# A change to a kernel

A Trainium2 kernel in Tile for eight cores. Each change is traced through the code before it is run; then its result is given, and at the end why.

## The reference

~~~python
import math
import jax, jax.numpy as jnp
from jax import lax
import numpy as np
D_MODEL = 2048
BATCH = 1
SEQ = 256
DEPTH = 1
CHUNK = 64
Q_BLOCK = 128
MIX_WIDTH = D_MODEL
MLA_HEADS = 8
MLA_Q_RANK = 512
MLA_KV_RANK = 256
MLA_NOPE_DIM = 128
MLA_ROPE_DIM = 64
MLA_V_DIM = 128
FOX_HEADS = 8
FOX_HEAD_DIM = 128
D_FF = 5632
MACARON_WEIGHT = 0.5
ROPE_THETA = 10000.0
EPS = 1e-6
N_MOD = 9
FOX_WIDTH = FOX_HEADS * FOX_HEAD_DIM
IN_SIZES = (MLA_Q_RANK, MLA_KV_RANK, MLA_ROPE_DIM, FOX_WIDTH, FOX_WIDTH, FOX_WIDTH, FOX_HEADS)
IN_WIDTH = sum(IN_SIZES)
IN_OFFSETS = tuple(int(v) for v in np.cumsum(IN_SIZES)[:-1])
kernel_name = "hybrid_mla_fox_macaron_adaln_block"
def rmsnorm(x, g):
    xf = x.astype(jnp.float32)
    xf = xf * lax.rsqrt(jnp.mean(xf * xf, axis=-1, keepdims=True) + EPS)
    return xf.astype(x.dtype) * g
def modulate(h, shift, scale):
    return h * (1 + scale[:, None, :]) + shift[:, None, :]
def swiglu(h, w_gate, w_up, w_down):
    return (jax.nn.silu(h @ w_gate) * (h @ w_up)) @ w_down
def rotary(x, pos):
    half = x.shape[-1] // 2
    inv = ROPE_THETA ** (-jnp.arange(half, dtype=jnp.float32) / half)
    ang = pos.astype(jnp.float32)[:, None] * inv[None, :]
    cos = jnp.cos(ang)[None, :, None, :].astype(x.dtype)
    sin = jnp.sin(ang)[None, :, None, :].astype(x.dtype)
    x1, x2 = x[..., :half], x[..., half:]
    return jnp.concatenate([x1 * cos - x2 * sin, x1 * sin + x2 * cos], axis=-1)
def blocked_attention(q, k, v, scale, logit_fn):
    S = q.shape[1]
    outs = []
    for i in range(S // Q_BLOCK):
        q0 = i * Q_BLOCK
        kv_len = q0 + Q_BLOCK
        s = jnp.einsum('bqhd,bkhd->bhqk', q[:, q0:kv_len], k[:, :kv_len]).astype(jnp.float32) * scale
        p = jax.nn.softmax(logit_fn(s, q0, kv_len), axis=-1)
        outs.append(jnp.einsum('bhqk,bkhd->bqhd', p.astype(v.dtype), v[:, :kv_len]))
    return jnp.concatenate(outs, axis=1)
def chunk_causal_logits(s, q0, kv_len):
    t = q0 + jnp.arange(Q_BLOCK)
    src = jnp.arange(kv_len)
    mask = (src[None, :] // CHUNK) <= (t[:, None] // CHUNK)
    return jnp.where(mask[None, None], s, -jnp.inf)
def hybrid_mixer(h, pos, w_in, b_forget, g_q_a, w_uq, g_kv_a, w_ukv, w_o):
    B, S, _ = h.shape
    proj = h @ w_in
    q_a, kv_a, k_pe, fq, fk, fv, f_logit = jnp.split(proj, IN_OFFSETS, axis=-1)
    q = (rmsnorm(q_a, g_q_a) @ w_uq).reshape(B, S, MLA_HEADS, MLA_NOPE_DIM + MLA_ROPE_DIM)
    kv = (rmsnorm(kv_a, g_kv_a) @ w_ukv).reshape(B, S, MLA_HEADS, MLA_NOPE_DIM + MLA_V_DIM)
    k_nope, v_mla = kv[..., :MLA_NOPE_DIM], kv[..., MLA_NOPE_DIM:]
    q_mla = jnp.concatenate([q[..., :MLA_NOPE_DIM], rotary(q[..., MLA_NOPE_DIM:], pos)], axis=-1)
    k_rope = rotary(k_pe[:, :, None, :], pos)
    k_mla = jnp.concatenate(
        [k_nope, jnp.broadcast_to(k_rope, (B, S, MLA_HEADS, MLA_ROPE_DIM))], axis=-1)
    o_mla = blocked_attention(q_mla, k_mla, v_mla,
                              1.0 / math.sqrt(MLA_NOPE_DIM + MLA_ROPE_DIM), chunk_causal_logits)
    log_f = jax.nn.log_sigmoid((f_logit + b_forget).astype(jnp.float32))
    cum = jnp.cumsum(log_f, axis=1).transpose(0, 2, 1)
    def fox_logits(s, q0, kv_len):
        bias = cum[:, :, q0:kv_len, None] - cum[:, :, None, :kv_len]
        t = q0 + jnp.arange(Q_BLOCK)
        mask = jnp.arange(kv_len)[None, :] <= t[:, None]
        return jnp.where(mask[None, None], s + bias, -jnp.inf)
    o_fox = blocked_attention(fq.reshape(B, S, FOX_HEADS, FOX_HEAD_DIM),
                              fk.reshape(B, S, FOX_HEADS, FOX_HEAD_DIM),
                              fv.reshape(B, S, FOX_HEADS, FOX_HEAD_DIM),
                              1.0 / math.sqrt(FOX_HEAD_DIM), fox_logits)
    o = jnp.concatenate([o_mla.reshape(B, S, MLA_HEADS * MLA_V_DIM),
                         o_fox.reshape(B, S, FOX_WIDTH)], axis=-1)
    return o @ w_o
def setup_float32(seed: int = 0) -> dict:
    key = jax.random.key(0)
    ks = jax.random.split(key, 32)
    f32 = jnp.float32
    L, D = DEPTH, D_MODEL
    def w(k, shape, fan_in, mult=1.0):
        return jax.random.normal(k, shape, f32) * (mult * fan_in ** -0.5)
    def gain(k, dim):
        return 1.0 + 0.05 * jax.random.normal(k, (L, dim), f32)
    return {
        "x": jax.random.normal(ks[0], (BATCH, SEQ, D), f32),
        "c": jax.random.normal(ks[1], (BATCH, D), f32),
        "w_ada": w(ks[2], (L, D, N_MOD * D), D, 0.5),
        "b_ada": 0.02 * jax.random.normal(ks[3], (L, N_MOD * D), f32),
        "g_ffn1_pre": gain(ks[4], D),
        "g_ffn1_post": gain(ks[5], D),
        "w1_gate": w(ks[6], (L, D, D_FF), D),
        "w1_up": w(ks[7], (L, D, D_FF), D),
        "w1_down": w(ks[8], (L, D_FF, D), D_FF),
        "g_mix_pre": gain(ks[9], D),
        "g_mix_post": gain(ks[10], D),
        "w_in": w(ks[11], (L, D, IN_WIDTH), D),
        "b_forget": jax.random.uniform(ks[12], (L, FOX_HEADS), f32, 1.0, 4.0),
        "g_q_a": gain(ks[13], MLA_Q_RANK),
        "w_uq": w(ks[14], (L, MLA_Q_RANK, MLA_HEADS * (MLA_NOPE_DIM + MLA_ROPE_DIM)), MLA_Q_RANK),
        "g_kv_a": gain(ks[15], MLA_KV_RANK),
        "w_ukv": w(ks[16], (L, MLA_KV_RANK, MLA_HEADS * (MLA_NOPE_DIM + MLA_V_DIM)), MLA_KV_RANK),
        "w_o": w(ks[17], (L, MIX_WIDTH, D), MIX_WIDTH),
        "g_ffn2_pre": gain(ks[18], D),
        "g_ffn2_post": gain(ks[19], D),
        "w2_gate": w(ks[20], (L, D, D_FF), D),
        "w2_up": w(ks[21], (L, D, D_FF), D),
        "w2_down": w(ks[22], (L, D_FF, D), D_FF),
    }
def reference_float32(x, c, w_ada, b_ada, g_ffn1_pre, g_ffn1_post, w1_gate, w1_up, w1_down,
              g_mix_pre, g_mix_post, w_in, b_forget, g_q_a, w_uq, g_kv_a, w_ukv, w_o,
              g_ffn2_pre, g_ffn2_post, w2_gate, w2_up, w2_down):
    pos = jnp.arange(x.shape[1])
    cond = jax.nn.silu(c)
    for l in range(DEPTH):
        mod = cond @ w_ada[l] + b_ada[l]
        sh1, sc1, gt1, sh2, sc2, gt2, sh3, sc3, gt3 = jnp.split(mod, N_MOD, axis=-1)
        h = modulate(rmsnorm(x, g_ffn1_pre[l]), sh1, sc1)
        y = rmsnorm(swiglu(h, w1_gate[l], w1_up[l], w1_down[l]), g_ffn1_post[l])
        x = x + MACARON_WEIGHT * gt1[:, None, :] * y
        h = modulate(rmsnorm(x, g_mix_pre[l]), sh2, sc2)
        y = hybrid_mixer(h, pos, w_in[l], b_forget[l], g_q_a[l], w_uq[l], g_kv_a[l], w_ukv[l], w_o[l])
        x = x + gt2[:, None, :] * rmsnorm(y, g_mix_post[l])
        h = modulate(rmsnorm(x, g_ffn2_pre[l]), sh3, sc3)
        y = rmsnorm(swiglu(h, w2_gate[l], w2_up[l], w2_down[l]), g_ffn2_post[l])
        x = x + MACARON_WEIGHT * gt3[:, None, :] * y
    return x
_drawn_inputs = setup_float32
def setup_float32(seed=0):
    import zlib
    import numpy as np
    out = dict(_drawn_inputs(seed))
    spreads = {}
    factors = {'g_ffn1_pre': 5.306,
     'g_ffn1_post': 6.992,
     'g_mix_pre': 3.447,
     'g_mix_post': 3.882,
     'g_q_a': 8.0,
     'g_kv_a': 6.447,
     'g_ffn2_pre': 5.647,
     'g_ffn2_post': 8.0}
    for name, (base, spread) in spreads.items():
        noise = np.random.default_rng([zlib.crc32(name.encode()), seed]).standard_normal(out[name].shape)
        drawn = base * np.exp(spread * noise) if base else spread * noise
        out[name] = __import__('jax').numpy.asarray(drawn.astype(out[name].dtype))
    for name, factor in factors.items():
        out[name] = (out[name] * factor).astype(out[name].dtype)
    return out
def setup_inputs():
    return {k: jnp.asarray(v).astype(jnp.bfloat16) for k, v in setup_float32(0).items()}
def reference(**inputs):
    out = reference_float32(**{k: v.astype(jnp.float32) for k, v in inputs.items()})
    return jax.tree.map(lambda v: v.astype(jnp.bfloat16), out)
~~~

## The kernel

This version passes the check below. Parts that the changes do not touch are left out, as marked.

~~~python
import math
import numpy as np
import ml_dtypes
import concourse.bass as bass
from concourse import mybir
F32 = mybir.dt.float32
BF = mybir.dt.bfloat16
FH = mybir.dt.float16
AF = mybir.ActivationFunctionType
OP = mybir.AluOpType
AX = mybir.AxisListType
P = 128
D = 2048
KD = 16
NF = 6
EPS = 1e-6
AHEAD = 2.35
NEG = -1e30
def input_shard_spec():
    a = ("core_a", "core_b", "hbm")
    spec = {}
    for n in ("w1_gate", "w1_up", "w2_gate", "w2_up"):
        spec[n] = (None, None, a)
    for n in ("w1_down", "w2_down"):
        spec[n] = (None, a, None)
    return spec
# ... lines 27 to 44 left out
def _sel():
    e = np.zeros((104, P))
    for i in range(64):
        e[40 + i, i] = 1.0
        e[40 + (i + 32) % 64, 64 + i] = 1.0
    return e.astype(np.float16)
def kernel(tc, ins, outs):
    nc = tc.nc
    out = outs[0]
    G = [list(range(8))]
# ... lines 55 to 58 left out
    with contextlib.ExitStack() as st:
# ... lines 60 to 62 left out
        w1p = st.enter_context(tc.sbuf_pool(name="w1p", bufs=1))
        pg = st.enter_context(tc.psum_pool(name="pg", bufs=3))
        py = st.enter_context(tc.psum_pool(name="py", bufs=2))
        ps = st.enter_context(tc.psum_pool(name="ps", bufs=3))
        def T(shape, dt, name):
            return sb.tile(shape, dt, name=name, tag=name)
        def W(shape, dt, name):
            return wk.tile(shape, dt, name=name, tag=name)
        def V(shape, dt, name):
            return w1p.tile(shape, dt, name=name, tag=name)
        nc.scalar.preload_act_table_set("natural_log_exp_and_others")
        epst = T([P, 1], F32, "epst")
        nc.vector.memset(epst[:], EPS)
        def rsqrt(o, i, scale):
            nc.scalar.activation(o, i, AF.Ln, bias=epst[:], scale=scale)
            nc.scalar.activation(o, o, AF.Exp, scale=-0.5)
        def silu_mul(o, g, u, n):
            e = W([P, P], F32, "sg")
            nc.scalar.activation(e[0:n, :], g, AF.Exp, scale=-1.0)
            nc.scalar.activation(e[0:n, :], e[0:n, :], AF.Ln, bias=1.0)
            nc.scalar.activation(e[0:n, :], e[0:n, :], AF.Exp, scale=-1.0)
            nc.vector.tensor_mul(e[0:n, :], e[0:n, :], g)
            nc.vector.tensor_mul(o, e[0:n, :], u)
        st.enter_context(tc.manual_schedule(engines={mybir.EngineType.PE, mybir.EngineType.SP, mybir.EngineType.DVE, mybir.EngineType.Activation, mybir.EngineType.Pool}))
        yrecv = [[T([P, 8, 256], FH, f"yrecv{i}{a}") for a in range(2)] for i in range(2)]
        hall = [[T([P, 8, 256], FH, f"hall{i}{a}") for a in range(2)] for i in range(2)]
        vsets = [[0, 1], [2, 4], [3], [5], [7, 6], [8]]
        modall = [T([P, 8, len(v) * 2], F32, f"modall{i}") for i, v in enumerate(vsets)]
        latall = [T([104, 8, P], FH, f"latall{a}") for a in range(2)]
        wf = T([P, 8, 16], BF, "wf")
        shared = [t[:] for l in (*yrecv, *hall) for t in l] + [t[:] for t in (*modall[:5], *latall, wf)]
        nsem = 5 + 8 + 4 + 2 + 1
        ccst = st.enter_context(contextlib.ExitStack())
        cc = ccst.enter_context(tc.collective(replica_groups=G, shared_outs=shared, sems=nsem))
        semi = iter(cc.sems)
        def gather(dst, src, pattern):
            s = next(semi)
            i = cc.remote_dma_broadcast_einops(dst, src, remote_sem=s, repeat=pattern)
            cc.wait_inc(s, i, acquire=[dst])
# ... lines 102 to 104 left out
        def load(dst, src):
# ... lines 106 to 109 left out
            for j, t in reversed(heavy):
                if acc >= AHEAD:
                    tc.add_manual_dep(i.ins, j.ins.name,
# ... lines 113 to 115 left out
            for gi in gates:
                tc.add_manual_dep(i.ins, gi.name, mybir.DependencyInfo(mybir.DependencyClass.Sync, mybir.DependencyReason.DATA), reason="gate")
            gates.clear()
            heavy.append((i, us))
            if tiny and len(heavy) > 16:
                tiny.pop(0)()
# ... lines 122 to 124 left out
        ident = cb[:, 0:P]
        identh_t = T([P, P], FH, "identh")
        nc.vector.tensor_copy(out=identh_t[:], in_=ident)
        identh = identh_t[:]
# ... lines 129 to 132 left out
        onesb = onesb_t[:]
        o256 = T([P, P], BF, "o256")
        nc.vector.memset(o256[:], 1.0 / 256)
        o512 = T([P, P], BF, "o512")
        nc.vector.memset(o512[:], 1.0 / 512)
        onesf_t = T([P, P], F32, "onesf")
        nc.vector.memset(onesf_t[:], 1.0)
# ... lines 140 to 147 left out
        x_tok = [wk.tile([P, D], BF, name="xtok", tag="big4") for a in range(2)]
# ... lines 149 to 154 left out
        def load_ada(j):
            tt = []
            for h in range(2):
                t = wad.tile([P, 8, 256], BF, name="wada", tag="wada")
                tt.append(t)
                for e in range(2):
                    r0 = h * 1024 + e * 512
                    src = ins["w_ada"][0, r0:r0 + 512, bass.ds(pid * 256 + j * D, 256)]
                    load(t[:, e * 4:(e + 1) * 4, :], src.rearrange("(k p) c -> p k c", p=P))
            return tt
# ... lines 165 to 169 left out
        nc.gpsimd.memset(wd[64:128, 2, :], 0.0)
        hT = [T([P, 6, P], FH, f"hT{a}") for a in range(2)]
        for a in range(2):
            nc.gpsimd.memset(hT[a][64:128, 2, :], 0.0)
        def load_gu(pre, nm, c0, n, t, off, kp):
            src = ins[f"{pre}_{nm}"][0, :, c0:c0 + n].rearrange("(k p) c -> p k c", p=P)
            for k in range(0, KD, kp):
                load(t[:, k:k + kp, off:off + n], src[:, k:k + kp, :])
        def load_d(pre, g):
            c = slice(g * 512, (g + 1) * 512)
            src = ins[f"{pre}_down"]
            load(wd[:, 0:2, c], src[0, 0:256, c].rearrange("(f p) c -> p f c", p=P))
            load(wd[0:64, 2, c], src[0, 256:320, c])
            load(wd[:, 3:5, c], src[0, 320:576, c].rearrange("(f p) c -> p f c", p=P))
            load(wd[:, 5, c], src[0, 576:704, c])
        def load_ffn(pre, ada=()):
            for pt in (("gate", 0, 320, wA, 0, 4), ("up", 0, 256, wB, 0, 4), ("up", 256, 448, wA, 320, 2), ("gate", 320, 384, wB, 256, 2)):
                load_gu(pre, *pt)
            for g in range(4):
                load_d(pre, g)
            for j in ada:
                wa[j] = load_ada(j)
# ... lines 192 to 197 left out
        cf = T([P, 2 * P], F32, "cf")
        sel = T([104, P], FH, "sel")
        sel_d = nc.inline_tensor(_sel(), name="seld")
        wfv = ins["w_in"][0, bass.ds(pid * 256, 256), 3904:3912].rearrange("(k p) c -> p k c", p=P)
        for d_, s_ in ((wfo[:], wfv), (bf_[0:1, 0:1], ins["b_forget"][0:1, bass.ds(pid, 1)]),
                       (glr[0:4, :], gq[0, 0:416].rearrange("(s p) -> s p", p=104)), (glr[4:5, 0:96], gq[0:1, 416:512]),
                       (glr[4:5, 96:104], gkv[0:1, 0:8]), (glr[5:7, :], gkv[0, 8:216].rearrange("(s p) -> s p", p=104)),
                       (glr[7:8, 0:40], gkv[0:1, 216:256]), (cf[:], cf_d[:, :]), (sel[:], sel_d[:, :])):
            tiny.append(lambda d_=d_, s_=s_: nc.sync.dma_start(out=d_, in_=s_))
        pT_ps = ps.tile([P, 112], BF, name="pT_ps", tag="ps")
        nc.tensor.transpose(pT_ps[:, 0:16], par[0:16, :], ident[0:16, 0:16])
        cond = T([P, 16], FH, "cond")
        ce = T([P, 16], F32, "ce")
        nc.scalar.activation(ce[:], pT_ps[:, 0:16], AF.Exp, scale=-1.0)
        nc.vector.tensor_scalar(out=ce[:], in0=ce[:], scalar1=1.0, scalar2=None, op0=OP.add)
        nc.vector.reciprocal(out=ce[:], in_=ce[:])
        nc.vector.tensor_mul(cond[:], ce[:], pT_ps[:, 0:16])
        pT2 = ps.tile([P, 112], BF, name="pT2", tag="ps")
# ... lines 216 to 219 left out
        def load_bias():
            bT = ps.tile([P, 2, 10], BF, name="bT", tag="ps")
            for c in range(2):
                nc.tensor.transpose(bT[:, c, 0:9], bown[:, c, :], ident[0:9, 0:9])
            nc.vector.tensor_copy(out=badaT[:].rearrange("p j c -> p c j"), in_=bT[:, :, 0:9])
        rope2 = cf[:, :]
        modown = {}
        def modvec(j):
            i = [i for i, v in enumerate(vsets) if j in v][0]
            if i not in modown:
                modown[i] = W([P, 2 * len(vsets[i])], F32, f"modown{i}")
            n = vsets[i].index(j)
            pm = ps.tile([P, 2], F32, name="pm", tag="ps")
            for c in range(2):
                for k in range(KD):
                    nc.tensor.matmul(pm[:, c:c + 1], lhsT=wa[j][k // 8][:, k % 8, c * P:(c + 1) * P],
                                     rhs=cond[:, k:k + 1], start=(k == 0), stop=(k == KD - 1))
            if j == 0:
                load_bias()
            nc.vector.tensor_add(modown[i][:, 2 * n:2 * n + 2], pm[:], badaT[:, j, :])
        def modsend(i):
            gather(modall[i][:], modown[i][:], "R p f -> S p R f")
        def mods(i):
            for j in vsets[i]:
                modvec(j)
            modsend(i)
        def mvec(j):
            for i, vs in enumerate(vsets):
                if j in vs:
                    n = vs.index(j)
                    return modall[i][:, :, 2 * n:2 * n + 2]
        def gain(i):
            return gains[:, i, :].rearrange("p (r c) -> p r c", c=2)
        def make_B(j_sc, gi, name):
            t = T([P, 8, 2], F32, name)
            nc.vector.scalar_tensor_tensor(out=t[:], in0=mvec(j_sc), scalar=1.0, in1=gain(gi), op0=OP.add, op1=OP.mult)
            return t[:].rearrange("p r c -> p (r c)")
        def make_A(j, gi, wgt, name):
            t = T([P, 8, 2], F32, name)
            nc.vector.scalar_tensor_tensor(out=t[:], in0=mvec(j), scalar=float(wgt), in1=gain(gi), op0=OP.mult, op1=OP.mult)
            return t[:].rearrange("p r c -> p (r c)")
        def make_S(j, name):
            t = T([P, 8, 2], F32, name)
            nc.vector.tensor_copy(out=t[:], in_=mvec(j))
            return t[:].rearrange("p r c -> p (r c)")
        xnT = [T([P, KD, P], FH, f"xnT{a}") for a in range(2)]
        h1 = xnT
        dgs = []
        for a in range(2):
            ss = W([P, 1], F32, "ss")
            junk = xnT[a][:].rearrange("p k t -> p (k t)").bitcast(BF)
            nc.scalar.activation(junk, x_tok[a][:], AF.Square, accum_out=ss[:])
            rs = W([P, 1], F32, "rs")
            rsqrt(rs[:], ss[:], 1.0 / D)
            dg = W([P, P], FH, "dg")
            nc.vector.tensor_scalar(out=dg[:], in0=ident, scalar1=rs[:], scalar2=None, op0=OP.mult)
            dgs.append(dg)
        def xprep(a, g):
            tp = py.tile([P, 4, P], F32, name="tp", tag="yp")
            for kk in range(4):
                k = g * 4 + kk
                nc.tensor.matmul(tp[:, kk, :], lhsT=x_tok[a][:, k * P:(k + 1) * P], rhs=dgs[a][:], start=True, stop=True)
            if g % 2 == 0:
                nc.scalar.copy(out=xnT[a][:, g * 4:(g + 1) * 4, :], in_=tp[:])
            else:
                nc.vector.tensor_copy(out=xnT[a][:, g * 4:(g + 1) * 4, :], in_=tp[:])
        xT = [T([P, KD, 16], F32, f"xT{a}") for a in range(2)]
        xx = [T([P, 16], F32, f"xx{a}") for a in range(2)]
        def own_x():
            tpo = ps.tile([P, KD, 32], BF, name="tpo", tag="ps")
            for k in range(KD):
                nc.tensor.transpose(tpo[:, k, :], xo[:, k * P:(k + 1) * P], ident[0:32, 0:32])
            for a in range(2):
                nc.vector.tensor_copy(out=xT[a][:], in_=tpo[:, :, a * 16:(a + 1) * 16])
        def colsums(sq, n):
            pst = ps.tile([P, n, 16], F32, name="pst", tag="ps")
            for k in range(KD):
                nc.tensor.matmul(pst[:], lhsT=onesb, rhs=sq[:, :, k, :], start=(k == 0), stop=(k == KD - 1))
            return pst
        def own_xx():
            for a in range(2):
                sq = w1p.tile([P, 1, KD, 16], BF, name="xsq", tag="s3")
                nc.scalar.activation(sq[:, 0, :, :], xT[a][:], AF.Square)
                pst = colsums(sq[:], 1)
                nc.vector.tensor_copy(out=xx[a][:], in_=pst[:, 0, :])
        def warm(n):
            t = py.tile([P, 4, P], F32, name="warm", tag="yp")
            for _ in range(n):
                nc.tensor.matmul(t[:].rearrange("p a b -> p (a b)"), lhsT=ident, rhs=x_tok[0][:, 0:512], start=True, stop=True)
        for g in range(4):
            xprep(0, g)
# ... lines 311 to 321 left out
        for a in range(2):
            for k in range(KD):
                if k % 4 == 2:
                    nc.scalar.activation(h1[a][:, k, :], xnT[a][:, k, :], AF.Identity, bias=S1[:, k:k + 1], scale=B1[:, k:k + 1])
                else:
                    (nc.gpsimd if k % 4 == 3 else nc.vector).tensor_scalar(
                        out=h1[a][:, k, :], in0=xnT[a][:, k, :], scalar1=B1[:, k:k + 1], scalar2=S1[:, k:k + 1], op0=OP.mult, op1=OP.add)
        def gate_up(f, hk, a):
            t = pg.tile([P, 2, P], F32, name="gu", tag="gu")
            gu_mm(f, hk, t, 0)
            gu_mm(f, hk, t, 1)
            gu_act(f, a, t)
        def gate_up_split(f, hk, a):
            t = pg.tile([P, 2, P], F32, name="gu", tag="gu")
            gu_mm(f, hk, t, 0)
            def rest():
                gu_mm(f, hk, t, 1)
                gu_act(f, a, t)
            return rest
        def gate_up2(hkf):
            tt = [pg.tile([P, 4, P], F32, name="gu2", tag="gu") for _ in range(2)]
            for a in range(2):
                for f in range(2):
                    gu_mm(f, hkf(a), tt[f][:, 2 * a:2 * a + 2, :], 0)
            for f in range(2):
                for a in range(2):
                    gu_mm(f, hkf(a), tt[f][:, 2 * a:2 * a + 2, :], 1)
                for a in range(2):
                    gu_act(f, a, tt[f][:, 2 * a:2 * a + 2, :])
        def gu_mm(f, hk, t, w):
            def mm(u, lf):
                for k in range(KD):
                    nc.tensor.matmul(t[:, u, :], lhsT=lf(k), rhs=hk(k), start=(k == 0), stop=(k == KD - 1))
            if f < 2:
                if w == 0:
                    mm(0, lambda k: wA[:, k, f * P:(f + 1) * P])
                else:
                    mm(1, lambda k: wB[:, k, f * P:(f + 1) * P])
            elif f == 2:
                if w == 0:
                    mm(0, lambda k: wA[:, k, 256:384])
            elif w == 0:
                mm(1, lambda k: wA[:, k, f * P:(f + 1) * P])
            else:
                mm(0, lambda k: wB[:, k, (f - 1) * P:f * P])
        def gu_act(f, a, t):
            if f == 2:
                silu_mul(hT[a][0:64, f, :], t[0:64, 0, :], t[64:128, 0, :], 64)
            else:
                silu_mul(hT[a][:, f, :], t[:, 0, :], t[:, 1, :], P)
        def proj_out(i, a, terms, fill=None, evac=None, step=2):
            ysend = wk.tile([P, 8, KD, 16], FH, name="ysend", tag="big4")
            for g in range(4):
                t = py.tile([P, 4, P], F32, name="yp", tag="yp")
# ... lines 376 to 380 left out
                dst = ysend[:, :, g * 4:(g + 1) * 4, :].rearrange("p s k t -> p k s t")
                (evac or (nc.scalar.copy if g % 2 == 0 else nc.vector.tensor_copy))(out=dst, in_=src)
                if g % step == step - 1:
                    k0, k1 = (g + 1 - step) * 4, (g + 1) * 4
                    s = next(semi)
                    o = yrecv[i][a][:, :, k0 * 16:k1 * 16]
                    inc = cc.remote_dma_broadcast_einops(o, ysend[:, :, k0:k1, :].rearrange("p s k t -> p s (k t)"),
                                                         remote_sem=s, rearrange="R p S f -> S p R f")
                    cc.wait_inc(s, inc, acquire=[o])
# ... lines 390 to 392 left out
        def go(g, n=1):
            for _ in range(n):
                next(g, None)
        def reduce_dve(yr):
            y = w1p.tile([P, KD, 16], F32, name="ysum", tag="xb")
            nc.vector.tensor_reduce(out=y[:].rearrange("p k t -> p (k t)"), in_=yr[:].rearrange("p r f -> p f r"),
                                    axis=AX.X, op=OP.add)
            return y
        def reduce(yr):
            yp = ps.tile([P, KD, 16], F32, name="ysum", tag="ps")
            for h in range(2):
                for r in range(8):
                    nc.tensor.matmul(yp[:, h * 8:(h + 1) * 8, :].rearrange("p k t -> p (k t)"), lhsT=identh,
                                     rhs=yr[:, r, h * 128:(h + 1) * 128], start=(r == 0), stop=(r == 7))
            return yp
        def bk(v):
            return v.unsqueeze(2).to_broadcast([P, KD, 16])
        def bt(v):
            return v.unsqueeze(1).to_broadcast([P, KD, 16])
        def exchange(yr, a, A, B, S, i):
            x, x2 = xT[a], xx[a]
            B = B() if callable(B) else B
            xb = V([P, KD, 16], F32, "xb")
            AB = W([P, KD], F32, "AB")
            nc.vector.tensor_mul(AB[:], A, B)
            nc.vector.tensor_mul(xb[:], x[:], bk(B))
            yield
            y = reduce(yr() if callable(yr) else yr)
            s3 = V([P, 3, KD, 16], BF, "s3")
            t = V([P, KD, 16], F32, "yA")
            tb = V([P, KD, 16], F32, "tb")
            yield
            nc.vector.tensor_mul(t[:], y[:], bk(A))
            nc.scalar.activation(s3[:, 0, :, :], y[:], AF.Square)
            nc.scalar.activation(s3[:, 2, :, :], t[:], AF.Square)
            nc.vector.tensor_mul(s3[:, 1, :, :], x[:], t[:])
            nc.vector.tensor_mul(tb[:], y[:], bk(AB[:]))
            yield
            pst = colsums(s3, 3)
            r = W([P, 16], F32, "r")
            rsqrt(r[:], pst[:, 0, :], 1.0 / D)
            u = W([P, 16], F32, "u")
            nc.vector.tensor_mul(u[:], pst[:, 2, :], r[:])
            nc.vector.scalar_tensor_tensor(out=u[:], in0=pst[:, 1, :], scalar=2.0, in1=u[:], op0=OP.mult, op1=OP.add)
            nc.vector.tensor_mul(u[:], u[:], r[:])
            nc.vector.tensor_add(x2[:], u[:], x2[:])
            r2 = W([P, 16], F32, "r2")
            rsqrt(r2[:], x2[:], 1.0 / D)
            yield
            nc.vector.tensor_mul(tb[:], tb[:], bt(r[:]))
            nc.vector.tensor_add(xb[:], xb[:], tb[:])
            nc.vector.tensor_mul(xb[:], xb[:], bt(r2[:]))
            ho = W([P, KD, 16], FH, "ho")
            nc.vector.tensor_add(ho[:], xb[:], bk(S() if callable(S) else S))
            gather(hall[i][a][:], ho[:].rearrange("p k t -> p (k t)"), "R p f -> S p R f")
            yield
            nc.vector.tensor_mul(t[:], t[:], bt(r[:]))
            nc.vector.tensor_add(x[:], x[:], t[:])
            yield
        def hk_of(i, a):
            v = hall[i][a][:].rearrange("p r (k t) -> p r k t", t=16)
            return lambda k: v[:, :, k, :]
        def down(i, a, fill=None, evac=None, step=2):
            return proj_out(i, a, [((lambda dk, f=f: wd[:, f, dk * P:(dk + 1) * P]), hT[a][:, f, :]) for f in range(6)], fill, evac, step)
        wi = T([P, KD, 512], BF, "wi")
        w_in = ins["w_in"]
        QS = [(s, slice(0, 96 if s == 4 else 104)) for s in range(5)]
        KVS = [(4, slice(96, 104)), (5, slice(0, 104)), (6, slice(0, 104)), (7, slice(0, 40))]
        nc.gpsimd.memset(wi[:, :, 105:128], 0.0)
        gl = T([104, 8], F32, "gl")
        def ld_in(c0, off, n, kp):
            src = w_in[0, :, off].rearrange("(k p) c -> p k c", p=P)
            for k in range(0, KD, kp):
                load(wi[:, k:k + kp, c0:c0 + n], src[:, k:k + kp, :])
        def load_lat():
            ld_in(1, bass.ds(pid * 104, 104), 104, 8)
        def load_fox(n):
            ld_in(128 + n * 128, bass.ds(pid * 128 + 832 + n * 1024, 128), 128, 4)
        wraw_t = []
        def load_up():
            wraw = wad.tile([P, 2048], BF, name="wraw", tag="wada")
            wq = wraw[:, 0:960].rearrange("p (s c) -> p s c", c=192)
            wk_ = wraw[:, 960:1984].rearrange("p (s c) -> p s c", c=256)
            v = ins["w_uq"][0, :, bass.ds(pid * 192, 192)]
            nc.sync.dma_start(out=wq[0:104, 0:4, :], in_=v[0:416].rearrange("(s p) c -> p s c", p=104))
            nc.sync.dma_start(out=wq[0:96, 4, :], in_=v[416:512])
            v = ins["w_ukv"][0, :, bass.ds(pid * 256, 256)]
            nc.sync.dma_start(out=wk_[96:104, 0, :], in_=v[0:8])
            nc.sync.dma_start(out=wk_[0:104, 1:3, :], in_=v[8:216].rearrange("(s p) c -> p s c", p=104))
            nc.sync.dma_start(out=wk_[0:40, 3, :], in_=v[216:256])
            wraw_t.extend([wq, wk_])
        wo = T([P, 2, D], BF, "wo")
        def load_wo():
            for n in range(2):
                for c in range(0, D, 1024):
                    load(wo[:, n, c:c + 1024], ins["w_o"][0, bass.ds(pid * 128 + n * 1024, 128), c:c + 1024])
        wuqt = []
        wkv = T([104, 4, 256], FH, "wkv")
        bsel = T([1, 1], F32, "bsel")
        def prep():
            wq, wk_ = wraw_t
            wuq = sb.tile([104, 5, 256], FH, name="wuq", tag="xnT0")
            wuqt.append(wuq)
            for s, rs in QS:
                nc.vector.tensor_scalar(out=wuq[rs, s, 0:192], in0=wq[rs, s, :], scalar1=gl[rs, s:s + 1], scalar2=None, op0=OP.mult)
            for rs, ss in ((slice(0, 104), slice(0, 4)), (slice(0, 96), slice(4, 5))):
                nc.vector.tensor_copy(out=wuq[rs, ss, 192:224], in_=wuq[rs, ss, 160:192])
                nc.vector.tensor_copy(out=wuq[rs, ss, 224:256], in_=wuq[rs, ss, 128:160])
            for s, rs in KVS:
                nc.vector.tensor_scalar(out=wkv[rs, s - 4, :], in0=wk_[rs, s - 4, :], scalar1=gl[rs, s:s + 1], scalar2=None, op0=OP.mult)
        def prep_g():
            gather(wf[:], wfo[:].rearrange("p k c -> p (k c)"), "R p f -> S p R f")
            tg = ps.tile([104, 8], BF, name="tg", tag="ps")
            nc.tensor.transpose(tg[:], glr[:], ident[0:8, 0:8])
            nc.vector.tensor_copy(out=gl[:], in_=tg[:])
        def prep_f():
            v = wf[:].rearrange("p r (k c) -> p (r k) c", c=8)
            nc.vector.tensor_copy(out=wi[:, :, 0:1], in_=v[:, :, bass.ds(pidv, 1)])
            nc.vector.tensor_copy(out=bsel[:], in_=bf_[0:1, 0:1])
        def h1k(a):
            return lambda k: h1[a][:, k, :]
        load_ffn("w1", (2, 4))
        load_up()
# ... lines 516 to 523 left out
        H = [h1k(0), h1k(1)]
        for a in range(2):
            for f in range(2):
                gate_up(f, H[a], a)
        for f in range(2, 6):
            gate_up(f, H[0], 0)
        prep_g()
        gate_up(2, H[1], 1)
        yrA = down(0, 0)
        modvec(2)
        modvec(4)
        modsend(1)
        gate_up(3, H[1], 1)
        A1, B2 = make_A(2, 1, 0.5, "A1"), make_B(4, 2, "B2")
        exA = exchange(yrA, 0, A1, B2, lambda: S2, 0)
        go(exA, 3)
        gate_up(4, H[1], 1)
        go(exA)
        modvec(3)
        modsend(2)
        S2 = make_S(3, "S2")
        go(exA)
        gate_up(5, H[1], 1)
        prep_f()
        prep()
        go(exA)
        kfT, vf, kn, kr, vm, lgf, nrow = [], [], [], [], [], [], []
        SCM = 1.0 / math.sqrt(192.0)
        SCF = 1.0 / math.sqrt(128.0)
        def softmax_p(S, n, scale):
            w = n * P
            mx = W([P, 1], F32, "mx")
            nc.vector.reduce_max(out=mx[:], in_=S[:, 0:w], axis=AX.X)
            nm = W([P, 1], F32, "nm")
            nc.vector.tensor_scalar(out=nm[:], in0=mx[:], scalar1=-scale, scalar2=None, op0=OP.mult)
            pr = V([P, 256], F32, "pr")
            sm = W([P, 1], F32, "sm")
            nc.scalar.activation(pr[:, 0:w], S[:, 0:w], AF.Exp, bias=nm[:], scale=scale, accum_out=sm[:])
            rc = W([P, 1], F32, "rc")
            nc.vector.reciprocal(out=rc[:], in_=sm[:])
            pb = W([P, 256], FH, "pb")
            nc.vector.tensor_scalar(out=pb[:, 0:w], in0=pr[:, 0:w], scalar1=rc[:], scalar2=None, op0=OP.mult)
            return pb
        def attend(pb, n, vs):
            pt = ps.tile([P, 2, P], FH, name="pt", tag="ps")
            for b in range(n):
                nc.tensor.transpose(pt[:, b, :], pb[:, b * P:(b + 1) * P], identh)
            pT = V([P, 2, P], FH, "pT")
            nc.vector.tensor_copy(out=pT[:, 0:n, :], in_=pt[:, 0:n, :])
            po = ps.tile([P, P], F32, name="po", tag="ps")
            for b in range(n):
                nc.tensor.matmul(po[:], lhsT=vs[b], rhs=pT[:, b, :], start=(b == 0), stop=(b == n - 1))
            oT = W([P, P], FH, "oT")
            nc.scalar.copy(out=oT[:], in_=po[:])
            return oT
        def mixer_half(a):
            hk = hk_of(0, a)
            def projT(c0, n):
                t = pg.tile([P, 2, P], F32, name="gu", tag="gu")
                for k in range(KD):
                    nc.tensor.matmul(t[0:n, 0, :], lhsT=wi[:, k, c0:c0 + n], rhs=hk(k), start=(k == 0), stop=(k == KD - 1))
                return t
            t = projT(0, 128)
            lat = V([105, P], FH, "lat")
            nc.vector.tensor_copy(out=lat[:], in_=t[0:105, 0, :])
            f96 = slice(0, 1)
            z = V([P, P], F32, "z")
            nc.vector.tensor_scalar(out=z[f96, :], in0=t[f96, 0, :], scalar1=bsel[f96, :], scalar2=None, op0=OP.add)
            gather(latall[a][:], lat[1:105, :], "R p f -> S p R f")
            yield
            t = projT(384, 128)
            vT = V([P, P], FH, "vT")
            nc.vector.tensor_copy(out=vT[:], in_=t[:, 0, :])
            tv = ps.tile([P, P], FH, name="tv", tag="ps")
            nc.tensor.transpose(tv[:], vT[:], identh)
            v = T([P, P], FH, f"vf{a}")
            nc.vector.tensor_copy(out=v[:], in_=tv[:])
            vf.append(v)
            yield
            az = V([P, P], F32, "az")
            nc.scalar.activation(az[f96, :], z[f96, :], AF.Abs)
            nc.scalar.activation(az[f96, :], az[f96, :], AF.Exp, scale=-1.0)
            nc.scalar.activation(az[f96, :], az[f96, :], AF.Ln, bias=1.0)
            nc.vector.scalar_tensor_tensor(out=z[f96, :], in0=z[f96, :], scalar=0.0, in1=az[f96, :], op0=OP.min, op1=OP.subtract)
            nc.vector.tensor_scalar(out=z[f96, :], in0=z[f96, :], scalar1=-math.sqrt(128.0), scalar2=None, op0=OP.mult)
            ncum = T([P, P], F32, f"ncum{a}")
            nc.vector.tensor_tensor_scan(out=ncum[f96, :], data0=onesf[f96, :], data1=z[f96, :],
                                         initial=0.0 if a == 0 else nrow[0][f96, P - 1:P], op0=OP.mult, op1=OP.add)
            nrow.append(ncum)
            t = projT(128, 128)
            qf = V([P, P], FH, "qf")
            nc.scalar.copy(out=qf[:], in_=t[:, 0, :])
            yield
            t = projT(256, 128)
            kf = T([P, P], FH, f"kf{a}")
            nc.scalar.copy(out=kf[:], in_=t[:, 0, :])
            kfT.append(kf)
            S = ps.tile([P, 256], F32, name="S", tag="ps")
            for b in range(a + 1):
                o = S[:, b * P:(b + 1) * P]
                nc.tensor.matmul(o, lhsT=qf[:], rhs=kfT[b][:], start=True, stop=False)
                if b == a:
                    nc.tensor.matmul(o, lhsT=ident, rhs=causalm, start=False, stop=False)
                nc.tensor.matmul(o, lhsT=onesf[f96, :], rhs=nrow[b][f96, :], start=False, stop=True)
            yield
            pbF = softmax_p(S, a + 1, SCF)
            yield
            L = latall[a]
            wuq = wuqt[0]
            sq = V([104, 8, P], BF, "lsq")
            nc.scalar.activation(sq[:, 4:8, :], L[:, 4:8, :], AF.Square)
            nc.vector.tensor_mul(sq[:, 0:4, :], L[:, 0:4, :], L[:, 0:4, :])
            t = pg.tile([P, 3, P], F32, name="pkv", tag="gu")
            tq = pg.tile([P, 2, P], F32, name="pq", tag="gu")
            pst = ps.tile([P, 2 * P + 1], F32, name="plat", tag="ps")
            nc.tensor.matmul(t[:, 2, :], lhsT=sel[:], rhs=L[:, 7, :], start=True, stop=True)
            for s, rs in KVS:
                nc.tensor.matmul(t[:, 0, :], lhsT=wkv[rs, s - 4, 0:P], rhs=L[rs, s, :], start=(s == 4), stop=(s == 7))
            for s, rs in KVS:
                nc.tensor.matmul(t[:, 1, :], lhsT=L[rs, s, :], rhs=wkv[rs, s - 4, P:2 * P], start=(s == 4), stop=(s == 7))
            for u in range(2):
                for s, rs in QS:
                    nc.tensor.matmul(tq[:, u, :], lhsT=wuq[rs, s, u * P:(u + 1) * P], rhs=L[rs, s, :], start=(s == 0), stop=(s == 4))
            for s, rs in KVS:
                nc.tensor.matmul(pst[:, 0:P], lhsT=o256[rs, :], rhs=sq[rs, s, :], start=(s == 4), stop=(s == 7))
            for s, rs in KVS:
                nc.tensor.matmul(pst[:, 2 * P:2 * P + 1], lhsT=sq[rs, s, :], rhs=o256[rs, 0:1], start=(s == 4), stop=(s == 7))
            for s, rs in QS:
                nc.tensor.matmul(pst[:, P:2 * P], lhsT=o512[rs, :], rhs=sq[rs, s, :], start=(s == 0), stop=(s == 4))
            k1 = w1p.tile([P, P], F32, name="k1", tag="az")
            nc.vector.tensor_mul(k1[:], t[:, 2, :], rope2[:, a * P:(a + 1) * P])
            kr_ = T([64, P], FH, f"kr{a}")
            nc.vector.tensor_add(kr_[:], k1[0:64, :], k1[64:128, :])
            kr.append(kr_)
            yield
            r = V([P, 2 * P + 1], F32, "lr")
            rsqrt(r[:], pst[:], 1.0)
            rr = V([P, P], F32, "rr")
            nc.vector.tensor_mul(rr[:], rope2[:, a * P:(a + 1) * P], r[:, P:2 * P])
            k_ = T([P, P], FH, f"kn{a}")
            nc.vector.tensor_mul(k_[:], t[:, 0, :], r[:, 0:P])
            kn.append(k_)
            v_ = T([P, P], FH, f"vm{a}")
            nc.scalar.activation(v_[:], t[:, 1, :], AF.Copy, scale=r[:, 2 * P:2 * P + 1])
            vm.append(v_)
            qm = V([P, P], FH, "qm")
            nc.vector.tensor_mul(qm[:], tq[:, 0, :], r[:, P:2 * P])
            rt = V([P, P], F32, "rt")
            nc.vector.tensor_mul(rt[:], tq[:, 1, :], rr[:])
            qr = V([64, P], FH, "qr")
            nc.vector.tensor_add(qr[:], rt[0:64, :], rt[64:128, :])
            yield
            oF = attend(pbF, a + 1, [t[:] for t in vf])
            yield
            S = ps.tile([P, 256], F32, name="S", tag="ps")
            for b in range(a + 1):
                o = S[:, b * P:(b + 1) * P]
                nc.tensor.matmul(o, lhsT=qm[:], rhs=kn[b][:], start=True, stop=False)
                if b == a:
                    nc.tensor.matmul(o, lhsT=ident, rhs=chunkm, start=False, stop=False)
                nc.tensor.matmul(o, lhsT=qr[:], rhs=kr[b][:], start=False, stop=True)
            yield
            pbM = softmax_p(S, a + 1, SCM)
            yield
            oM = attend(pbM, a + 1, [t[:] for t in vm])
            yield
            yr2[a] = proj_out(1, a, [((lambda dk: wo[:, 0, dk * P:(dk + 1) * P]), oM[:]),
                                     ((lambda dk: wo[:, 1, dk * P:(dk + 1) * P]), oF[:])], fillo.get(a))
            yield
        yr2 = [None, None]
        fillo = {}
        mA, mB = mixer_half(0), mixer_half(1)
        def fillB(g):
            if g == 1:
                go(mA)
        yrB = down(0, 1, fillB, evac=nc.scalar.copy)
        load_ffn("w2")
        wa[8] = load_ada(8)
        exB = exchange(yrB, 1, A1, B2, S2, 0)
        go(mA, 6 - 1)
        go(exB)
        go(mA, 1)
        go(mA, 1)
        go(exB)
        modvec(5)
        modsend(3)
        go(mA, 1)
        go(exB)
        modvec(7)
        modvec(6)
        modsend(4)
        go(mA, 2)
        fillo[0] = lambda g: go(exB) if g in (1, 3) else None
        go(mA, 1)
        A2 = make_A(5, 3, 1.0, "A2")
        B3, S3 = make_B(7, 4, "B3"), make_S(6, "S3")
        ex2A = exchange(yr2[0], 0, A2, B3, S3, 1)
        go(exB)
        go(ex2A, 3)
        go(mB)
        go(ex2A)
        go(mB)
        go(ex2A)
        go(mB, 3)
        go(ex2A)
        h20 = hk_of(1, 0)
        gate_up(0, h20, 0)
        go(mB, 3)
        gate_up(1, h20, 0)
        go(mB, 2)
        gate_up(2, h20, 0)
        go(mB, 1)
        gate_up(3, h20, 0)
        go(mB, 1)
        ex2B = exchange(yr2[1], 1, A2, B3, S3, 1)
        go(ex2B)
        gate_up(4, h20, 0)
        gate_up(5, h20, 0)
        go(ex2B, 3)
        go(ex2B, 3)
        ccst.close()
        yrecv.append([sb.tile([P, 8, 256], FH, name=f"yr2{a}", tag=f"yrecv0{a}") for a in range(2)])
        fin = sb.tile([P, 2, D], BF, name="fin", tag="wi")
        cc = ccst.enter_context(tc.collective(replica_groups=G, shared_outs=[fin[:], modall[5][:]] + [t[:] for t in yrecv[2]], sems=11))
        semi = iter(cc.sems)
        def final(yr, a, parts):
            kp = KD // parts
            sq = V([P, 3, KD, 16], BF, "s3")
            yA = V([P, KD, 16], F32, "yA")
            ys = ps.tile([P, KD, 16], F32, name="ysum", tag="ps")
            pst = ps.tile([P, 16], F32, name="pst", tag="ps")
            for h in range(parts):
                c = slice(h * kp, (h + 1) * kp)
                for r in range(8):
                    nc.tensor.matmul(ys[:, c, :].rearrange("p k t -> p (k t)"), lhsT=identh,
                                     rhs=yr[:, r, h * kp * 16:(h + 1) * kp * 16], start=(r == 0), stop=(r == 7))
                nc.scalar.activation(sq[:, 0, c, :], ys[:, c, :], AF.Square)
                nc.vector.tensor_mul(yA[:, c, :], ys[:, c, :], A3[:, c].unsqueeze(2).to_broadcast([P, kp, 16]))
            for k in range(KD):
                nc.tensor.matmul(pst[:], lhsT=onesb, rhs=sq[:, 0, k, :], start=(k == 0), stop=(k == KD - 1))
            r = W([P, 16], F32, "r")
            rsqrt(r[:], pst[:], 1.0 / D)
            yield
            xf = W([P, KD, 16], BF, "xf")
            ob = sb.tile([16, KD, P], BF, name="ob", tag="xo")
            for g in range(2):
                c = slice(g * 8, (g + 1) * 8)
                nc.vector.tensor_mul(yA[:, c, :], yA[:, c, :], r[:].unsqueeze(1).to_broadcast([P, 8, 16]))
                nc.vector.tensor_add(xf[:, c, :], yA[:, c, :], xT[a][:, c, :])
                tp = ps.tile([16, 8, P], BF, name="tpf", tag="ps")
                for kk in range(8):
                    nc.tensor.transpose(tp[:, kk, :], xf[:, g * 8 + kk, :], ident)
                if g == 0:
                    nc.scalar.copy(out=ob[:, c, :], in_=tp[:])
                else:
                    nc.vector.tensor_copy(out=ob[:, c, :], in_=tp[:])
                cols = slice(g * 1024, (g + 1) * 1024)
                gather(fin[:, a, cols], ob[:, c, :].rearrange("t k p -> t (k p)"), "R t f -> S (R t) f")
                nc.sync.dma_start(out=out[0, a * P:(a + 1) * P, cols], in_=fin[:, a, cols])
            yield
        gate_up(0, hk_of(1, 1), 1)
        yr = down(2, 0)
        mods(5)
        gate_up(1, hk_of(1, 1), 1)
        gate_up(2, hk_of(1, 1), 1)
        A3 = make_A(8, 5, 0.5, "A3")
        gate_up(3, hk_of(1, 1), 1)
        gate_up(4, hk_of(1, 1), 1)
        fA = final(yr, 0, 2)
        gate_up(5, hk_of(1, 1), 1)
        go(fA, 2)
        fB = final(down(2, 1, step=1), 1, 4)
        go(fB, 2)
~~~

## The check

Each version is built for the chip and then run in the instruction-level simulator with its race detector on. The run must end, and the outputs must be finite and agree with the reference within bounds. A version can fail by a data race, a semaphore race, a deadlock, NaN or inf, wrong values, a read of memory that it has not written, or a refusal by the build. The simulator fills memory that was never written with NaN and refuses most reads of bytes that still belong to an earlier tile. Tile gives a tile its slot at its first write; tiles of one tag take their slots in the order in which the code first writes them, while other ready work may be reordered; a deadlock over slots is found when the kernel is built.

## Change 1, to the kernel above

~~~diff
--- before.py
+++ after.py
@@ -600,6 +600,34 @@
             nc.vector.tensor_copy(out=v[:], in_=tv[:])
             vf.append(v)
             yield
+            L = latall[a]
+            wuq = wuqt[0]
+            sq = V([104, 8, P], BF, "lsq")
+            nc.scalar.activation(sq[:, 4:8, :], L[:, 4:8, :], AF.Square)
+            nc.vector.tensor_mul(sq[:, 0:4, :], L[:, 0:4, :], L[:, 0:4, :])
+            tk = pg.tile([P, 3, P], F32, name="pkv", tag="gu")
+            tq = pg.tile([P, 2, P], F32, name="pq", tag="gu")
+            pst = ps.tile([P, 2 * P + 1], F32, name="plat", tag="ps")
+            nc.tensor.matmul(tk[:, 2, :], lhsT=sel[:], rhs=L[:, 7, :], start=True, stop=True)
+            for s, rs in KVS:
+                nc.tensor.matmul(tk[:, 0, :], lhsT=wkv[rs, s - 4, 0:P], rhs=L[rs, s, :], start=(s == 4), stop=(s == 7))
+            for s, rs in KVS:
+                nc.tensor.matmul(tk[:, 1, :], lhsT=L[rs, s, :], rhs=wkv[rs, s - 4, P:2 * P], start=(s == 4), stop=(s == 7))
+            for u in range(2):
+                for s, rs in QS:
+                    nc.tensor.matmul(tq[:, u, :], lhsT=wuq[rs, s, u * P:(u + 1) * P], rhs=L[rs, s, :], start=(s == 0), stop=(s == 4))
+            for s, rs in KVS:
+                nc.tensor.matmul(pst[:, 0:P], lhsT=o256[rs, :], rhs=sq[rs, s, :], start=(s == 4), stop=(s == 7))
+            for s, rs in KVS:
+                nc.tensor.matmul(pst[:, 2 * P:2 * P + 1], lhsT=sq[rs, s, :], rhs=o256[rs, 0:1], start=(s == 4), stop=(s == 7))
+            for s, rs in QS:
+                nc.tensor.matmul(pst[:, P:2 * P], lhsT=o512[rs, :], rhs=sq[rs, s, :], start=(s == 0), stop=(s == 4))
+            k1 = w1p.tile([P, P], F32, name="k1", tag="az")
+            nc.vector.tensor_mul(k1[:], tk[:, 2, :], rope2[:, a * P:(a + 1) * P])
+            kr_ = T([64, P], FH, f"kr{a}")
+            nc.vector.tensor_add(kr_[:], k1[0:64, :], k1[64:128, :])
+            kr.append(kr_)
+            yield
             az = V([P, P], F32, "az")
             nc.scalar.activation(az[f96, :], z[f96, :], AF.Abs)
             nc.scalar.activation(az[f96, :], az[f96, :], AF.Exp, scale=-1.0)
@@ -618,53 +646,23 @@
             kf = T([P, P], FH, f"kf{a}")
             nc.scalar.copy(out=kf[:], in_=t[:, 0, :])
             kfT.append(kf)
-            S = ps.tile([P, 256], F32, name="S", tag="ps")
+            Sf = ps.tile([P, 256], F32, name="S", tag="ps")
             for b in range(a + 1):
-                o = S[:, b * P:(b + 1) * P]
+                o = Sf[:, b * P:(b + 1) * P]
                 nc.tensor.matmul(o, lhsT=qf[:], rhs=kfT[b][:], start=True, stop=False)
                 if b == a:
                     nc.tensor.matmul(o, lhsT=ident, rhs=causalm, start=False, stop=False)
                 nc.tensor.matmul(o, lhsT=onesf[f96, :], rhs=nrow[b][f96, :], start=False, stop=True)
-            yield
-            pbF = softmax_p(S, a + 1, SCF)
-            yield
-            L = latall[a]
-            wuq = wuqt[0]
-            sq = V([104, 8, P], BF, "lsq")
-            nc.scalar.activation(sq[:, 4:8, :], L[:, 4:8, :], AF.Square)
-            nc.vector.tensor_mul(sq[:, 0:4, :], L[:, 0:4, :], L[:, 0:4, :])
-            t = pg.tile([P, 3, P], F32, name="pkv", tag="gu")
-            tq = pg.tile([P, 2, P], F32, name="pq", tag="gu")
-            pst = ps.tile([P, 2 * P + 1], F32, name="plat", tag="ps")
-            nc.tensor.matmul(t[:, 2, :], lhsT=sel[:], rhs=L[:, 7, :], start=True, stop=True)
-            for s, rs in KVS:
-                nc.tensor.matmul(t[:, 0, :], lhsT=wkv[rs, s - 4, 0:P], rhs=L[rs, s, :], start=(s == 4), stop=(s == 7))
-            for s, rs in KVS:
-                nc.tensor.matmul(t[:, 1, :], lhsT=L[rs, s, :], rhs=wkv[rs, s - 4, P:2 * P], start=(s == 4), stop=(s == 7))
-            for u in range(2):
-                for s, rs in QS:
-                    nc.tensor.matmul(tq[:, u, :], lhsT=wuq[rs, s, u * P:(u + 1) * P], rhs=L[rs, s, :], start=(s == 0), stop=(s == 4))
-            for s, rs in KVS:
-                nc.tensor.matmul(pst[:, 0:P], lhsT=o256[rs, :], rhs=sq[rs, s, :], start=(s == 4), stop=(s == 7))
-            for s, rs in KVS:
-                nc.tensor.matmul(pst[:, 2 * P:2 * P + 1], lhsT=sq[rs, s, :], rhs=o256[rs, 0:1], start=(s == 4), stop=(s == 7))
-            for s, rs in QS:
-                nc.tensor.matmul(pst[:, P:2 * P], lhsT=o512[rs, :], rhs=sq[rs, s, :], start=(s == 0), stop=(s == 4))
-            k1 = w1p.tile([P, P], F32, name="k1", tag="az")
-            nc.vector.tensor_mul(k1[:], t[:, 2, :], rope2[:, a * P:(a + 1) * P])
-            kr_ = T([64, P], FH, f"kr{a}")
-            nc.vector.tensor_add(kr_[:], k1[0:64, :], k1[64:128, :])
-            kr.append(kr_)
             yield
             r = V([P, 2 * P + 1], F32, "lr")
             rsqrt(r[:], pst[:], 1.0)
             rr = V([P, P], F32, "rr")
             nc.vector.tensor_mul(rr[:], rope2[:, a * P:(a + 1) * P], r[:, P:2 * P])
             k_ = T([P, P], FH, f"kn{a}")
-            nc.vector.tensor_mul(k_[:], t[:, 0, :], r[:, 0:P])
+            nc.vector.tensor_mul(k_[:], tk[:, 0, :], r[:, 0:P])
             kn.append(k_)
             v_ = T([P, P], FH, f"vm{a}")
-            nc.scalar.activation(v_[:], t[:, 1, :], AF.Copy, scale=r[:, 2 * P:2 * P + 1])
+            nc.scalar.activation(v_[:], tk[:, 1, :], AF.Copy, scale=r[:, 2 * P:2 * P + 1])
             vm.append(v_)
             qm = V([P, P], FH, "qm")
             nc.vector.tensor_mul(qm[:], tq[:, 0, :], r[:, P:2 * P])
@@ -673,8 +671,6 @@
             qr = V([64, P], FH, "qr")
             nc.vector.tensor_add(qr[:], rt[0:64, :], rt[64:128, :])
             yield
-            oF = attend(pbF, a + 1, [t[:] for t in vf])
-            yield
             S = ps.tile([P, 256], F32, name="S", tag="ps")
             for b in range(a + 1):
                 o = S[:, b * P:(b + 1) * P]
@@ -683,7 +679,11 @@
                     nc.tensor.matmul(o, lhsT=ident, rhs=chunkm, start=False, stop=False)
                 nc.tensor.matmul(o, lhsT=qr[:], rhs=kr[b][:], start=False, stop=True)
             yield
+            pbF = softmax_p(Sf, a + 1, SCF)
+            yield
             pbM = softmax_p(S, a + 1, SCM)
+            yield
+            oF = attend(pbF, a + 1, [t[:] for t in vf])
             yield
             oM = attend(pbM, a + 1, [t[:] for t in vm])
             yield
@@ -700,47 +700,41 @@
         load_ffn("w2")
         wa[8] = load_ada(8)
         exB = exchange(yrB, 1, A1, B2, S2, 0)
-        go(mA, 6 - 1)
-        go(exB)
-        go(mA, 1)
-        go(mA, 1)
-        go(exB)
+        go(mA, 9)
+        go(exB, 2)
         modvec(5)
         modsend(3)
         go(mA, 1)
         go(exB)
+        fillo[0] = lambda g: go(exB) if g in (1, 3) else None
+        go(mA, 1)
         modvec(7)
         modvec(6)
         modsend(4)
-        go(mA, 2)
-        fillo[0] = lambda g: go(exB) if g in (1, 3) else None
-        go(mA, 1)
+        go(exB)
         A2 = make_A(5, 3, 1.0, "A2")
         B3, S3 = make_B(7, 4, "B3"), make_S(6, "S3")
         ex2A = exchange(yr2[0], 0, A2, B3, S3, 1)
-        go(exB)
-        go(ex2A, 3)
+        go(ex2A, 4)
         go(mB)
         go(ex2A)
-        go(mB)
+        go(mB, 4)
         go(ex2A)
-        go(mB, 3)
-        go(ex2A)
-        h20 = hk_of(1, 0)
+        h20, h21 = hk_of(1, 0), hk_of(1, 1)
         gate_up(0, h20, 0)
-        go(mB, 3)
+        go(mB, 4)
         gate_up(1, h20, 0)
         go(mB, 2)
         gate_up(2, h20, 0)
         go(mB, 1)
         gate_up(3, h20, 0)
-        go(mB, 1)
         ex2B = exchange(yr2[1], 1, A2, B3, S3, 1)
         go(ex2B)
         gate_up(4, h20, 0)
+        go(ex2B, 2)
         gate_up(5, h20, 0)
-        go(ex2B, 3)
-        go(ex2B, 3)
+        go(ex2B, 2)
+        go(ex2B)
         ccst.close()
         yrecv.append([sb.tile([P, 8, 256], FH, name=f"yr2{a}", tag=f"yrecv0{a}") for a in range(2)])
         fin = sb.tile([P, 2, D], BF, name="fin", tag="wi")
@@ -781,16 +775,15 @@
                 gather(fin[:, a, cols], ob[:, c, :].rearrange("t k p -> t (k p)"), "R t f -> S (R t) f")
                 nc.sync.dma_start(out=out[0, a * P:(a + 1) * P, cols], in_=fin[:, a, cols])
             yield
-        gate_up(0, hk_of(1, 1), 1)
         yr = down(2, 0)
+        for f in range(3):
+            gate_up(f, h21, 1)
         mods(5)
-        gate_up(1, hk_of(1, 1), 1)
-        gate_up(2, hk_of(1, 1), 1)
         A3 = make_A(8, 5, 0.5, "A3")
-        gate_up(3, hk_of(1, 1), 1)
-        gate_up(4, hk_of(1, 1), 1)
+        gate_up(3, h21, 1)
+        gate_up(4, h21, 1)
         fA = final(yr, 0, 2)
-        gate_up(5, hk_of(1, 1), 1)
-        go(fA, 2)
-        fB = final(down(2, 1, step=1), 1, 4)
+        gate_up(5, h21, 1)
+        go(fA)
+        fB = final(down(2, 1, lambda g: go(fA) if g == 0 else None, step=1), 1, 4)
         go(fB, 2)
~~~

### Trace

1. The hunks in order.
   - mixer_half, first hunk: the latent block (`lsq`, `pkv` now named `tk`, `pq`, `plat`, `k1`, `kr`) moves up to become stage 3. It touches pool tags "gu", "ps" and "az".
   - mixer_half, second hunk: the Fox score tile becomes `Sf`. The `softmax_p` for Fox and its `attend` move down, and `t[:, 0]`/`t[:, 1]` become `tk`.
   - mixer_half, third and fourth hunks: the tail order becomes MLA scores, pbF, pbM, oF, oM, proj_out.
   - Driver hunk: stage counts change, and `modvec(7)`/`modvec(6)`/`modsend(4)` move after mA's output projection. `h21` is named early and ex2B's steps are regrouped.
   - Final hunk: `down(2, 0)` comes first, and fA's second stage runs as a fill at `g == 0`.

2. mixer_half stages now, by yield: 1 lat and gather; 2 vf; 3 latent; 4 forget scan and qf; 5 kf and Sf; 6 `lr`, kn, vm, qm, qr; 7 S; 8 pbF; 9 pbM; 10 oF; 11 oM; 12 proj_out. mA is stepped 1 (fillB) + 9 + 1 + 1 = 12, so `fillo[0]` is set before stage 12 reads `fillo.get(a)`. mB is stepped 1 + 4 + 4 + 2 + 1 = 12, before `exchange(yr2[1], ...)`. Neither `yr2` entry is passed while still None.

3. exchange has six yields. exB: 2 + 1 + 2 (fill at g 1 and 3) + 1 = 6. ex2A: 4 + 1 + 1 = 6. ex2B: 1 + 2 + 2 + 1 = 6. Is `hall[1][0]` gathered before `gate_up(0, h20, 0)`? ex2A's fifth step gathers it before `go(mB, 4)`. `hall[0][1]` is gathered by exB's fifth step, inside mA's stage 12, ahead of mB's first `projT`. `hall[1][1]` comes from ex2B step 5, before `ccst.close()`; naming `h21` earlier only builds a view.

4. Do stage 3's reads have writers? `L = latall[a]` is filled by stage 1's `gather`, whose `cc.wait_inc(s, i, acquire=[dst])` covers it. `wuqt[0]` and `wkv` come from `prep()`, which runs before the mixers. `sel` and `rope2` are loaded earlier. For mA, stage 1 runs inside down(0, 1) and stage 3 after it. Every core sends its lat before it needs the others' lat, so there is no cross-core cycle.

5. Can the "gu" pool (3 banks) block? `tk` and `tq` live from stage 3 to stage 6. In stage 4, `projT(128)` takes the third bank and ACT's `qf` copy frees it. In stage 5, `projT(256)` takes it again and `kf`'s copy frees it. For mB, `gate_up(0, h20, 0)` lies between stages 5 and 6 and needs one bank. That is the third, and its silu reads free it without any instruction of stage 6. Only one such tile is asked for before stage 6 releases the pair, so the count peaks at 3 of 3.

6. The "ps" pool (3 banks): `plat` lives 3 to 6, `Sf` 5 to 8, `S` 7 to 9. Stage 5 holds plat and Sf; stage 7 holds Sf and S. Stages 10 and 11 take `pt` and `po` after both score tiles are read. After `go(exB, 2)`, `ysum` is held until exB step 3. Between them, `pm` from modvec(5), then `pt` and `po`, rotate through the other two banks, each freed by a read already next in line. For mB, the only exchange step between stages 3 and 8 is ex2A's sixth, which uses no PSUM. `gate_up` uses none of this tag. No cycle forms.

7. pbF and pbM are now live together under W tag "pb": pbM is written in stage 9 and pbF read in stage 10. Does wk have two slots? Its opening line is left out, but the code keeps both `xtok` tiles (tag "big4") and both `dg` tiles live from wk at once. `xprep` reads `dgs[a]` after both are made. So wk holds at least two per tag, and two pb tiles fit. mB's pair is written after mA's attends. oF and oM already lived together.

8. Single-slot V tags. `k1` shares "az": it is first written in stage 3 and read by the `kr_` add. `az` is written in stage 4, after that release, and for mB the same order repeats. `z` is written in stage 1 and last read by the stage 4 scan, before mB's. `pr`: pbM's Exp on ACT waits for pbF's DVE read, which is earlier on DVE. `pT` is refilled for oM after oF's matmuls. xb, s3, yA and tb pass from exB to ex2A to ex2B, each finished before the next begins.

9. Names: `pst`, `r`, `tk`, `tq` survive the yields as generator locals. `t` is rebound by projT in stages 4 and 5, but stage 6 now reads `tk`. `Sf` is used in stage 8 and `S` in stage 9. Comprehension variables do not leak. Matmul start flags per bank keep the issue order of the old block. `plat`'s groups in one bank run one after another; a finished group's data stays, since the Trainium skill says that clearing the written bits does not clear data.

10. Moved modvec(7)/(6): could SP stall on `load_ada(8)` waiting for a wada slot they release, with PE ahead of them needing something behind that load? PE before modvec(7) needs lat and yrB, sent before the load; wi; wa[5] in modvec(5); and wo in stage 12. exB steps 4 and 5 need only step 3's data. The order of the wo load against wa[6] is left out. A cycle would need wo or wa[5] queued behind a load that waits on modvec(7), which no printed line shows. `mvec(7)` and `mvec(6)` are read only after `modsend(4)`; A2 reads modall[3], sent by `modsend(3)`.

11. Semaphores: the first collective still uses 5 + 8 + 4 + 2 + 1 = 20. The second uses 1 (mods 5) + 2 + 4 (step=1) + 4 (final) = 11, matching `sems=11`. Each `next(semi)` is used once, in the same order on all cores.

12. Final part. `down(2, 0)` reads hT[0], complete after `gate_up(5, h20, 0)`. A3 is made after mods(5) and before `go(fA)`. fA's second stage runs in the fill at g 0. Where proj_out calls `fill` is left out; callers filter on g themselves, so a call for each g is implied. If g 0 were skipped, the first 128 rows would stay unwritten. fB's `yA` and `s3` follow fA's last reads. `out` waits on its own fin gather, which each core issues beforehand, so no core waits on a later send.

13. Forecast: no fault is reached. The riskiest new overlap is the two live probability tiles together with tk/tq across a gate_up. The two live `dg` tiles from wk close the first, and three "gu" banks close the second. Some doubt remains for the unseen load order and the fill call.

Verdict before the run: it passes the check (chance of passing: 86 in 100).

### Result

The version passed the check.

## Why change 1 passed

A near version gave wrong values:

~~~text
AssertionError: relative error 4.734886e-01 > 2e-2
assert 0.4734886490061462 < 0.02
~~~

From that version to this one:

~~~diff
--- before.py
+++ after.py
@@ -647,7 +647,7 @@
             nc.scalar.copy(out=kf[:], in_=t[:, 0, :])
             kfT.append(kf)
-            S = ps.tile([P, 256], F32, name="S", tag="ps")
+            Sf = ps.tile([P, 256], F32, name="S", tag="ps")
             for b in range(a + 1):
-                o = S[:, b * P:(b + 1) * P]
+                o = Sf[:, b * P:(b + 1) * P]
                 nc.tensor.matmul(o, lhsT=qf[:], rhs=kfT[b][:], start=True, stop=False)
                 if b == a:
@@ -680,5 +680,5 @@
                 nc.tensor.matmul(o, lhsT=qr[:], rhs=kr[b][:], start=False, stop=True)
             yield
-            pbF = softmax_p(S, a + 1, SCF)
+            pbF = softmax_p(Sf, a + 1, SCF)
             yield
             pbM = softmax_p(S, a + 1, SCM)
~~~

The change moves the Fox softmax behind the MLA scores. Stage 5 allocates a score tile and stage 7 another, both with `name="S", tag="ps"`, and only then do stages 8 and 9 read them. Between the two, the Python name decides which bank each softmax reads.

In the near version both were bound to `S`. Stage 7's `S = ps.tile([P, 256], F32, name="S", tag="ps")` rebinds it, so `softmax_p(S, a + 1, SCF)` read the MLA logits at the Fox scale. The Fox logits, forget bias included, were never read, and the result was multiplied into `vf`. Everything stayed written, ordered and finite, so only the comparison objected: 4.734886e-01 against 2e-2.

Here `Sf = ps.tile(...)`, `o = Sf[:, b * P:(b + 1) * P]` and `pbF = softmax_p(Sf, a + 1, SCF)` keep the two apart. That rule comes from the code: a generator local holds its last binding across a `yield`. `tk` does the same for `pkv`, since `projT` results rebind `t` in stages 4 and 5 before stage 6 reads it. The old order was safe with one name because `pbF` was computed before `S` was bound again.

On a chip. No chip run of this version is shown, and a pass in the simulator leaves that open.

The trace in hindsight. The forecast was right. Step 9 decided it: "`Sf` is used in stage 8 and `S` in stage 9", with `tk` checked likewise.

Step 13 ranks another place as riskiest: "the two live probability tiles together with tk/tq across a gate_up". The near run shows that the rebound score name is one place that breaks.

Step 10 left the wada and wo load order open, and step 12 left the calls of `fill` in proj_out open. The pass settles both for this build. Step 10's "exB steps 4 and 5 need only step 3's data" is too narrow: step 4 also reads `xx[1]`, and step 5 also reads `xb` from step 1 and `S2`; all were made earlier, so its conclusion stands. Step 7 inferred wk's slot count from `dg` and `xtok`, since the pool's opening line is left out.

To carry over. When a change in a generator moves a tile's read past a later allocation bound to the same Python name, follow that name from each write to each read across the yields, because a rebound name can give finite wrong values with no ordering error.
